# A change to a kernel

A Trainium2 kernel in raw Bass. Each change is traced through the code before it is run; then its result is given, and at the end why.

## The inputs

From the reference program:

~~~python
D_MODEL = 1024
BATCH = 1
SEQ = 256
DEPTH = 1
MIX_W = D_MODEL
HEAD_DIM = 64
ATTN_W = MIX_W // 2
N_ATTN_HEADS = ATTN_W // HEAD_DIM
N_KV_HEADS = 2
KV_W = N_KV_HEADS * HEAD_DIM
WINDOW = 128
BLOCK = 128
RET_W = MIX_W - ATTN_W
N_RET_HEADS = 4
RET_HEAD_DIM = RET_W // N_RET_HEADS
RET_CHUNK = 128
IN_W = ATTN_W + 2 * KV_W + 4 * RET_W
D_FF = 2816
CONV_WIDTH = 3
RMS_EPS = 1e-6
GN_EPS = 1e-6
MASK_VALUE = -1e30
CHUNK = 64
N_HEADS_A = 4
HEAD_DIM_A = 64
WIDTH_A = N_HEADS_A * 2 * HEAD_DIM_A
Q_BLOCK = 128
N_HEADS_B = 8
HEAD_DIM_B = 64
WIDTH_B = N_HEADS_B * HEAD_DIM_B
N_PREV_CHUNKS = 8
REL_CLIP = 128
IN_COLS = 3 * WIDTH_A + 3 * WIDTH_B + 2 * D_MODEL
N_EXPERTS = 32
TOP_K = 4
D_FF_2 = 1024
SWIGLU_ALPHA = 1.702
SWIGLU_LIMIT = 7.0
EXPERT_BLOCK = 128
DEEPNORM_ALPHA = (2 * DEPTH) ** 0.25
DEEPNORM_BETA = (8 * DEPTH) ** -0.25
LN_EPS = 1e-5
_drawn_inputs = setup_inputs
def setup_inputs(seed=0):
    out = dict(first_inputs(seed))
    for name, value in second_inputs(seed + 1).items():
        if name != "x":
            out[name + "_2"] = value
    return out
def setup_inputs(seed=0):
    import zlib
    import numpy as np
    out = dict(_drawn_inputs(seed))
    spreads = {}
    factors = {'mix_post_norm': 2.766,
     'ffn_pre_norm': 2.836,
     'conv_b': 5.997,
     'ffn_post_norm': 4.146,
     'b_gate_2': 8.0,
     'lambda_q1_2': 8.0,
     'lambda_k1_2': 8.0,
     'lambda_q2_2': 64.0,
     'lambda_k2_2': 52.688,
     'subln_w_2': 7.486,
     'rel_bias_2': 8.0,
     'w_branch_b_2': 2.949,
     'ln1_b_2': 2.677,
     'b_router_2': 19.418,
     'b_exp_in_2': 26.366,
     'b_exp_out_2': 8.0,
     'ln2_b_2': 2.85}
    for name, (base, spread) in spreads.items():
        noise = np.random.default_rng([zlib.crc32(name.encode()), seed]).standard_normal(out[name].shape)
        drawn = base * np.exp(spread * noise) if base else spread * noise
        out[name] = __import__('jax').numpy.asarray(drawn.astype(out[name].dtype))
    for name, factor in factors.items():
        out[name] = (out[name] * factor).astype(out[name].dtype)
    return out
~~~

## The kernel

This version passes the check below. Parts that the changes do not touch are left out, as marked.

~~~python
from contextlib import ExitStack
import numpy as np
import concourse.bass as bass
from concourse import mybir
F32 = mybir.dt.float32
BF16 = mybir.dt.bfloat16
I32 = mybir.dt.int32
U32 = mybir.dt.uint32
F32R = mybir.dt.float32r
ALU = mybir.AluOpType
ACT = mybir.ActivationFunctionType
AX = mybir.AxisListType
P = 128
D = 1024
SEQ = 256
T = SEQ // P
KD = D // P
HEAD = 64
# ... lines 19 to 21 left out
E = 32
FE = 1024
XS = 32
XQ = P // XS
QW = D // XQ
TRIO = 3
SLOTS = TRIO * XS
PASSES = -(-SEQ // SLOTS)
TURNS = E + -(-SEQ * 4 // SLOTS) + 1
EARLY = 5
GROUPS = (((0, XS),), ((0, 2 * XS),), ((0, 2 * XS), (2 * XS, XS)))
HALF = 512
KEYS = P + 2 * P
NEG = -1e30
RMS_EPS, GN_EPS, LN_EPS = 1e-6, 1e-6, 1e-5
ALPHA = 2.0 ** 0.25
LAM_INIT = 0.8 - 0.6
ALIBI_HEADS, BAND_HEADS = 4, 8
# ... lines 40 to 51 stand in the diff
    stay[:, IDENT:IDENT + P] = i == j
# ... lines 53 to 55 left out
    stay[:, ONES:ONES + P] = 1.0
# ... lines 57 to 64 stand in the diff
    rel = i + P - k2
# ... lines 66 to 99 left out
aff0 aff1 conv0 conv1 gelu0 gelu1 y0 y1
# ... lines 101 to 107 stand in the diff
    x_dram = ins["x"].rearrange("b (t p) d -> p (b t) d", p=P)
    out_dram = out.rearrange("b (t p) d -> p (b t) d", p=P)
    with ExitStack() as ctx:
# ... lines 111 to 113 left out
        ring_mem = ctx.enter_context(nc.sbuf_tensor("ring_mem", [P, 3 * 4096], F32))
# ... lines 115 to 117 left out
        def splits(*places):
            with ExitStack() as early:
                return [early.enter_context(nc.sbuf_tensor(name, [P, *shape], dt)) for name, dt, *shape in places]
# ... lines 121 to 125 left out
        big_mem = ctx.enter_context(nc.sbuf_tensor("big_mem", [P, KD * 2 * FE + KD * D], F32))
        late = ctx.enter_context(nc.sbuf_tensor("late", [P, T * D], F32))
        x = ctx.enter_context(nc.sbuf_tensor("x", [P, T, D], F32))
        def sb(name, *shape, dt=F32):
            return ctx.enter_context(nc.sbuf_tensor(name, [P, *shape], dt))
        def carve(mem, places):
            at, got = 0, {}
            for name, shape in places:
                n = int(np.prod(shape))
                v = mem[:, at:at + n]
                if len(shape) == 2:
                    v = v.rearrange("p (a b) -> p a b", a=shape[0])
                if len(shape) == 3:
                    v = v.rearrange("p (a b c) -> p a b c", a=shape[0], b=shape[1])
                got[name] = v
                at += n
            assert at <= mem.shape[1], (at, mem.shape)
            return got
        slot = [ring_mem[:, 4096 * i:4096 * (i + 1)] for i in range(3)]
# ... lines 145 to 152 left out
        m1 = carve(big_mem, attn + [
            ("qT", (4, SEQ)), ("kva", (3 * SEQ,)), ("qrT", (4, SEQ)), ("krT", (4, SEQ)), ("vr", (T, HALF)),
            ("catT", (KD, SEQ)), ("ret", (T, HALF)), ("inner", (RET_HEADS, KEYS)), ("gate", (T, HALF)), ("spare", (W_PLACE - GATE_END,)),
            ("qraw", (T, HALF)), ("kraw", (T, HALF)), ("swap", (T, HALF)), ("qrot", (T, HALF)), ("krot", (T, HALF)), ("tab", (TAB1,))])
# ... lines 157 to 162 left out
        m2["tmp"] = m2["score"][:, 0, 0:2 * SEQ].rearrange("p (a n) -> p a n", a=2)
# ... lines 164 to 177 stand in the diff
        back_all = hT[:].rearrange("p k n -> p (k n)").rearrange("p (b n) -> p b n", n=SEQ)
        bc = sb("bc", 4, D)
        stay = sb("stay", STAY)
        stage = sb("stage", 2, P)
        cols = sb("cols", NCOL)
# ... lines 183 to 185 left out
        brow = sb("brow", E)
        router = sb("router", KD, E)
        rows = sb("rows", ROW)
        stat = sb("stat", 64)
        bn = sb("bn", 32)
# ... lines 191 to 196 stand in the diff
        sel = sb("sel", T, E)
        gate = sb("gate", T, E + 1)
        pos = sb("pos", T, E)
        posb = sb("posb", T, E + 1, PASSES + 1)
        ssum = sb("ssum", 8)
# ... lines 202 to 204 left out
        further = sb("further", 2, E + 1, dt=I32)
        key = sb("key", E)
        rank = sb("rank", E)
        turns = sb("turns", E + 1)
        order = sb("order", E + 1, dt=I32)
        rows_dram = nc.dram_tensor("rows_dram", (BAND_HEADS, ROW), F32).ap()
        ident = stay[:, IDENT:IDENT + P]
        aeye = stay[:, AEYE:AEYE + P]
        tri = stay[:, TRI:TRI + P]
        ones = stay[:, ONES:ONES + P]
        ps = ctx.enter_context(nc.psum_tensor("ps", [P, 8, 512], F32))
        block = ctx.enter_context(nc.Block())
        def both(banks):
            return ps[:, banks:banks + 2, :].rearrange("p a b -> p (a b)")
# ... lines 219 to 249 left out
        def _(sp):
            def load(n, src):
# ... lines 252 to 254 left out
                dst = kind[n % 3][:, :src.shape[1], :src.shape[2]]
                sp.dma_start(dst, src).then_inc(s[f"slot{n % 3}_in"], 16)
            sp.dma_start(x[:], x_dram).then_inc(s["x_in"], 16)
# ... lines 258 to 263 stand in the diff
            sp.dma_start(sinks[:], ins["attn_sinks"].partition_broadcast(P).rearrange("p a d -> p (a d)")).then_inc(s["small_in"], 16)
# ... lines 265 to 294 left out
            for c in range(10):
                load(15 + c, w_cols("w_in_2", HALF * c, HALF))
                if c == 2:
                    sp.wait_ge(s["h_tile"], 2 * T)
                    for i, name in enumerate(("ln1_g_2", "ln1_b_2", "ln2_g_2", "ln2_b_2")):
                        sp.dma_start(bc[:, i, :], ins[name].partition_broadcast(P).rearrange("p a d -> p (a d)")).then_inc(s["ln12_in"], 16)
            load(25, w_rows("w_branch_a_2", 0, 4))
# ... lines 302 to 324 stand in the diff
                for k in range(KD):
                    sp.wait_ge(s["gu_part"], KD * others + 1 + k)
                    sp.dma_start(win[:, k, :], win_x[cur, k]).then_inc(win_in[k], 16)
# ... lines 328 to 336 stand in the diff
            pool.wait_ge(s["rows_in"], 16)
            nc.gpsimd.tensor_copy(rows[0:BAND_HEADS, 0:PAD], rows[0:BAND_HEADS, PAD:PAD + 1].broadcast_to([BAND_HEADS, PAD])).then_inc(s["rows_ready"], 1)
            with pool.Fori(0, NF // 2) as j:
                pool.wait_ge(s["hi3"], j + 1)
                nc.gpsimd.tensor_tensor(quarter(w_lo, 3), up_slot[1][:, :, 1, :], quarter(w_hi, 3).bitcast(F32), ALU.subtract).then_inc(s["lo3"], 1)
            pool.wait_ge(s["m2_lo"], 2)
# ... lines 343 to 367 stand in the diff
                    place = place1(t, k) if n == 0 else ps[:, 4 + 2 * t + k // 4, P * (k % 4):P * (k % 4 + 1)]
# ... lines 369 to 433 left out
            def attend(j, lo, hi):
# ... lines 435 to 437 left out
                    turn(j - 1)
# ... lines 439 to 448 stand in the diff
            landed(pe, 1)
# ... lines 450 to 565 left out
# ... lines 566 to 571 stand in the diff
            for i in range(4):
# ... lines 573 to 578 stand in the diff
# ... lines 579 to 646 left out
            for n in range(2):
                landed(pe, 27 + n)
                for t in range(T):
# ... lines 650 to 652 left out
                    if n == 1:
# ... lines 654 to 668 stand in the diff
            mm(ps[:, 5, E:2 * E], tri, sel[:, 1, :], start=False, stop=True)
            mm(ps[:, 5, 2 * E:3 * E], ones, sel[:, 0, :], start=True, stop=False)
# ... lines 671 to 690 stand in the diff
                order_of = list(enumerate(blocks))
                return order_of if k % 2 else order_of[::-1]
            def gu(blocks, landed_all, tokens_all):
                def each(at, m, stationary, weights, start, stop):
                    w = D * m // P
                    bank = 4 + at // XS
                    for q in range(P // m):
                        for f in range(2 if m > XS else 1):
# ... lines 699 to 704 stand in the diff
                    if k == EARLY:
                        pe.wait_ge(s["xT_ready"], tokens_all)
# ... lines 707 to 714 left out
                    last = nc.tensor.transpose(ps[:, 4 + at // XS, P * t:P * (t + 1)], moe["source"][:, b, P * t:P * (t + 1)], ident)
# ... lines 716 to 734 left out
            def combine(b, at, m, nth):
# ... lines 736 to 744 left out
                for half in range(2):
# ... lines 746 to 753 left out
                    if half == 0:
                        pe.wait_ge(s["combined"], 2 * nth + 2)
# ... lines 756 to 763 stand in the diff
# ... lines 764 to 798 left out
            with pe.Fori(0, E) as e:
# ... lines 800 to 809 left out
                with pe.If(extra > 0):
                    with pe.If(extra < 2):
                        one_pass(GROUPS[1], landed_all, load_next)
                    with pe.If(extra > 1):
                        with pe.Fori(0, PASSES) as p:
                            with pe.If(more >= p):
                                one_pass(GROUPS[2], landed_all, load_next)
                            pe.nop()
# ... lines 818 to 823 stand in the diff
        def _(act):
            run = nc.scalar.activation
# ... lines 826 to 831 left out
            def root(place):
                roots[0] += 1
                act.wait_ge(s["square_ready"], roots[0])
                run(place, place, ACT.Sqrt).then_inc(s["root_ready"], 1)
            def norm_roots():
                for t in range(T):
                    root(bn[:, 16 * t + 13:16 * t + 14])
            def squares(src, n):
                for t in range(T):
# ... lines 841 to 851 stand in the diff
# ... lines 852 to 901 left out
# ... lines 902 to 908 stand in the diff
# ... lines 909 to 1002 left out
            for t in range(T):
                act.wait_ge(s["ffn_ps"], t + 1)
# ... lines 1005 to 1010 stand in the diff
                root(bn[:, 16 * t + 13:16 * t + 14])
# ... lines 1012 to 1062 left out
            for i in range(2):
                for g in range(2):
                    c = KD * g + 4 * i
# ... lines 1066 to 1088 stand in the diff
            def a_in(index, at, m):
# ... lines 1090 to 1102 stand in the diff
                sigmoid(base, *blocks[0])
# ... lines 1104 to 1136 left out
        def _(dve):
# ... lines 1138 to 1140 left out
            def link(ins_):
# ... lines 1142 to 1155 stand in the diff
                    tok = slice(P * t, P * (t + 1))
                    v.scalar_tensor_tensor(hT_lo[:, k, tok], place1(t, k), cols[:, PRE2 + k:PRE2 + k + 1],
                                           hT_hi[:, k, tok].bitcast(F32), ALU.mult, ALU.subtract).then_inc(s["hT_lo"], 1)
            def tile_low2(t):
                for q in range(2):
                    dve.wait_ge(s["tile_hi"], 6 + 2 * t + q + 1)
                    four = (slice(4 * q, 4 * q + 4), slice(P * t, P * (t + 1)))
                    v.tensor_tensor(hT_lo[:, four[0], four[1]], ps[:, 4 + 2 * t + q, :].rearrange("p (k n) -> p k n", k=4),
                                    hT2_hi[:, four[0], four[1]].bitcast(F32), ALU.subtract).then_inc(s["hT_lo"], 1)
# ... lines 1165 to 1176 left out
            def squared(place, scale, eps):
                powers[0] += 1
                v.tensor_scalar(place, place, scale, eps, ALU.mult, ALU.add).then_inc(s["square_ready"], 1)
                return powers[0]
            def inverted(place, n):
                dve.wait_ge(s["root_ready"], n)
                link(v.reciprocal(place, place))
            def normed(n, t, vec):
# ... lines 1185 to 1214 stand in the diff
                us = usum[:, u, :].rearrange("p (i m t) -> p i m t", i=4, m=2)
                dve.wait_ge(s["scores_ps"], u + 1)
                raw = ps[:, b:b + 2, 0:KEYS]
                if u < 8:
                    bias = m1["tab"][:, MASK1:MASK1 + KEYS] if u < 4 else m2["alibi"][:, u - 4, :]
# ... lines 1220 to 1260 left out
            rms_h(0, 2)
# ... lines 1262 to 1268 stand in the diff
            dve.wait_ge(s["small_in"], 16 * 11)
# ... lines 1270 to 1317 left out
            def low_up(j, b):
                dve.wait_ge(s[f"hi{b}"], j + 1)
# ... lines 1320 to 1325 stand in the diff
                v.tensor_tensor(x[:, t, :], x[:, t, :], h[:, t, :], ALU.add).then_inc(s["post_ready"], 1)
# ... lines 1327 to 1331 left out
                v.tensor_scalar(h[:, t, :], x[:, t, :], r, None, ALU.mult).then_inc(s["h_tile"], 1)
# ... lines 1333 to 1377 left out
            def low(p):
# ... lines 1379 to 1400 stand in the diff
                link(v.tensor_tensor(lamv[:, 2 * i, :], lamv[:, 2 * i, :], lamv[:, 2 * i + 1, :], ALU.mult))
# ... lines 1402 to 1414 left out
            for m in range(KD):
                dve.wait_ge(s["gates_ready"], 2 if m < 4 else 4)
                dve.wait_ge(s["branch_ps"], m + 1)
                v.tensor_tensor(mergedT[:, m, :], ps[:, 2 + m % 2, 0:SEQ], m2["gateT"][:, m, :], ALU.mult)
# ... lines 1419 to 1440 stand in the diff
            v.tensor_scalar(ssum[:, 0:T], top[:, :, 0], -1.0, None, ALU.mult).then_inc(s["own_dve"], 1)
            for t in range(T):
                last = v.max_index(topi[:, t, :], top[:, t, :], lg[:, t, :])
# ... lines 1444 to 1456 stand in the diff
            link(v.tensor_tensor(weight, weight, sel[:], ALU.mult))
            link(v.tensor_reduce(ssum[:, 2:4], weight, AX.X, ALU.add))
            link(v.reciprocal(ssum[:, 4:6], ssum[:, 2:4]))
            v.tensor_tensor(weight, weight, ssum[:, 4:6].unsqueeze(2).broadcast_to([P, T, E]), ALU.mult).then_inc(s["gates_done"], 1)
            dve.wait_ge(s["gates_done"], 1)
            v.memset(gate[:, :, E:E + 1], 0.0)
            v.memset(posb[:, :, E:E + 1, :], -1.0)
# ... lines 1464 to 1469 stand in the diff
                at, n = (0, TRIO - 1) if i == 0 else (TRIO - 1, PASSES - 1)
                whole = [P, E, n]
                steps = stay[:, IOTA + step:IOTA + step * n + 1:step].unsqueeze(1).broadcast_to(whole)
# ... lines 1473 to 1476 left out
            v.tensor_copy(further[:], cnt[:]).then_inc(s["counts_ready"], 1)
            dve.wait_ge(s["counts_ready"], 1)
            def pick(e, p):
                for t in range(T):
                    last = v.tensor_scalar(moe["picks"][:, t, :], stay[:, IOTA:IOTA + SLOTS], where(t, e, p), None, ALU.is_equal)
                last.then_inc(s["picks_ready"], 1)
# ... lines 1483 to 1489 left out
                    last = v.tensor_scalar(moe["source"][:, b, P * t:P * (t + 1)].rearrange("p (z m) -> p z m", m=m), copies, where(t, e, p),
                                           gate[:, t, bass.ds(e, 1)], ALU.is_equal, ALU.mult)
# ... lines 1492 to 1506 left out
                v.tensor_scalar(own, stay[:, bass.ds(OWN + e, 1)].broadcast_to([P, 2 * XS]), 0.0, None, ALU.is_equal).then_inc(s["own_ready"], 1)
            def output(at, m):
                w = D * m // P
                v.tensor_copy(moe["y"][:, KD * at:KD * at + w], ps[:, 4 + at // XS, 0:w]).then_inc(s["y_ready"], 1)
            base_reg, turn_reg, early_reg = (dve.alloc_register("dve_" + z) for z in ("base", "turn", "early"))
# ... lines 1512 to 1526 stand in the diff
# ... lines 1527 to 1529 left out
            v.tensor_copy(order[:], turns[:]).then_inc(s["order_ready"], 1)
# ... lines 1531 to 1557 left out
            with dve.Fori(0, E) as e:
# ... lines 1559 to 1583 left out
# ... lines 1584 to 1590 stand in the diff
        "ln1_b_2", "w_router_2", "b_router_2", "w_exp_in_2", "b_exp_in_2", "w_exp_out_2", "b_exp_out_2", "ln2_g_2", "ln2_b_2"]
def kernel(**inputs):
# ... lines 1593 to 1595 left out
    arrays, ins = {}, {}
# ... lines 1597 to 1599 left out
        ins[name] = nc.dram_tensor("in_" + name, a.shape, F32, kind="ExternalInput").ap()
# ... lines 1601 to 1604 left out
~~~

## The check

Each version is built for the chip and then run in the instruction-level simulator with its race detector on. The run must end, and the outputs must be finite and agree with the reference within bounds. A version can fail by a data race, a semaphore race, a deadlock, NaN or inf, wrong values, a read of memory that it has not written, or a refusal by the build. The simulator fills memory that was never written with NaN and refuses most reads of bytes that still belong to an earlier tile.

## Change 1, to the kernel above

~~~diff
--- before.py
+++ after.py
@@ -40,12 +40,12 @@
 REL = 128
 PAD = REL
 ROW = PAD + 2 * REL + 1
-IDENT, AEYE, FLIP, TRI, ONES, IOTA, OWN, EXPI, RANKS = 0, 128, 256, 384, 512, 640, 736, 769, 801
-STAY = 833
+IDENT, AEYE, FLIP, TRI, ONES, IOTA, OWN, EXPI, RANKS, FOLD = 0, 128, 256, 384, 512, 640, 736, 769, 801, 833
+STAY = 865
 MASK1, DECAY, ROTQ, ROTK = 0, KEYS, KEYS + 4 * KEYS, KEYS + 4 * KEYS + 512
 TAB1 = KEYS + 4 * KEYS + 1024
-TAP0, TAP1, PRE1, PRE2, BGATE, TAP2, CBIAS = 0, 44, 88, 96, 104, 120, 164
-NCOL = 208
+TAP0, TAP1, PRE1, PRE2, BGATE, TAP2, CBIAS, LN1G, LN1B = 0, 44, 88, 96, 104, 120, 164, 208, 216
+NCOL = 224
 def tables():
     i, j = np.arange(P)[:, None], np.arange(P)[None, :]
     stay = np.zeros((P, STAY), np.float32)
@@ -57,8 +57,9 @@
     stay[:, IOTA:IOTA + SLOTS] = np.arange(SLOTS)[None, :]
     stay[:, OWN:OWN + E + 1] = np.where(i < 3 * E, i % E - np.arange(E + 1)[None, :], 1)
     stay[:, EXPI:EXPI + E] = np.arange(E)[None, :]
-    stay[:, RANKS] = E - 1
-    stay[:, RANKS + 1:RANKS + E] = 13 * (np.arange(E - 1)[None, :] + 29) % (E - 1)
+    stay[:, RANKS:RANKS + 2] = E - 1, E - 2
+    stay[:, RANKS + 2:RANKS + E] = 13 * (np.arange(E - 2)[None, :] + 26) % (E - 2)
+    stay[:, FOLD:FOLD + E] = i % E == np.arange(E)[None, :]
     t1 = np.zeros((P, TAB1), np.float32)
     k2 = np.arange(SEQ)[None, :]
     t1[:, MASK1:MASK1 + P] = np.where(j <= i, 0.0, NEG)
@@ -101,7 +102,7 @@
 slot_used gates_ready branch_ps merged_ready out_ps
 rows_ready logits_ps sel_ready gates_done gateT_ps gateT_ready rank_ps counts_ready bias_zeroed bias_split gateT_zeroed
 h1_ready final_ready out_done
-own_ready picks_ready gather_ps xT_ready order_ready
+x_tile part_ps part_ready fold_ready fold_ps const_ready own_ready picks_ready gather_ps xT_ready order_ready
 gu_part gu_early g_ready u_ready gu_ready sig_ready a_ready aT_ps aT_ready source_ready back_ps back_ready y_part y_early y_ready combined
 """.split()
 def program(nc, ins, out):
@@ -164,14 +165,17 @@
         at = sum(int(np.prod(m2[n].shape[1:])) for n in ("score", "turned", "qaT", "kaT", "va", "qbT", "kbT", "vb", "gateT"))
         toep_flipped = big_mem[:, at:at + BAND_HEADS * SEQ].rearrange("p (h k) -> p h k", h=BAND_HEADS)
         moe = carve(ring_mem, [
-            ("bias", (2 * FE + D,)), ("gateT", (SEQ,)), ("own", (XS,)), ("picks", (T, SLOTS)),
-            ("source", (2, SEQ)), ("xT", (KD, SLOTS)), ("g", (TRIO * QW,)), ("sig", (TRIO * QW,)), ("u", (TRIO * QW,)),
-            ("a", (TRIO * QW,)), ("y", (TRIO * QW,)), ("pairs", (E, E))])
+            ("xT", (KD, SLOTS)), ("g", (TRIO * QW,)), ("sig", (TRIO * QW,)), ("u", (TRIO * QW,)),
+            ("a", (TRIO * QW,)), ("y", (TRIO * QW,)), ("pairs", (E, E)), ("part", (SEQ,)), ("chosen", (T, 4 * E))])
+        moe |= carve(slot[2], [
+            ("bias", (2 * FE + D,)), ("gateT", (SEQ,)), ("own", (XS,)), ("picks", (T, SLOTS)), ("source", (2, SEQ))])
+        assert sum(int(np.prod(moe[z].shape[1:])) for z in ("xT", "g", "sig", "u", "a", "y", "pairs", "part", "chosen")) <= 2 * 4096
         h = sb("h", T, D)
         hT_lo, = splits(("hT_lo", F32R, KD, SEQ))
         hT = sb("hT", KD, SEQ)
         mergedT = late[:].rearrange("p (k n) -> p k n", k=KD)
-        h1 = late[:].rearrange("p (t d) -> p t d", t=T)
+        h1 = h
+        last_h = late[:].rearrange("p (t d) -> p t d", t=T)
         bias_parts = moe["bias"].bitcast(BF16).rearrange("p (n z) -> p n z", z=2)[:, 0:2 * FE, 1]
         own = moe["own"].bitcast(BF16)
         aT_all = x[:].rearrange("p t d -> p (t d)")
@@ -191,6 +195,8 @@
         usum = sb("usum", 12, 16)
         lam = sb("lam", 8)
         lg = sb("lg", T, E)
+        lg_const = sb("lg_const", 2, E)
+        lg_shift = sb("lg_shift", T, E)
         top = sb("top", T, 8)
         topi = sb("topi", T, 8, dt=U32)
         topf = sb("topf", T, 8)
@@ -258,6 +264,8 @@
             sp.dma_start(stage[0:88, 0, :], cw[0:88]).then_inc(s["cols_in"], 16)
             sp.dma_start(stage[PRE1:PRE1 + 8, 0, :], ins["mix_pre_norm"][0].rearrange("(f p) -> f p", p=P)).then_inc(s["cols_in"], 16)
             sp.dma_start(stage[PRE2:PRE2 + 8, 0, :], ins["ffn_pre_norm"][0].rearrange("(f p) -> f p", p=P)).then_inc(s["cols_in"], 16)
+            sp.dma_start(stage[88:96, 1, :], ins["ln1_g_2"][0].rearrange("(f p) -> f p", p=P)).then_inc(s["cols_in"], 16)
+            sp.dma_start(stage[96:104, 1, :], ins["ln1_b_2"][0].rearrange("(f p) -> f p", p=P)).then_inc(s["cols_in"], 16)
             for n, (c0, w) in enumerate(mix1_cols[:3]):
                 load(n, w_cols("w_in", c0, w))
             sp.dma_start(m1["tab"], ins["tab_mix1"]).then_inc(s["tab1_in"], 16)
@@ -302,23 +310,20 @@
             load(26, w_rows("w_branch_b_2", 0, 4))
             for n in range(2):
                 load(27 + n, w_cols("w_out_2", HALF * n, HALF))
+            sp.wait_ge(s["bias_zeroed"], 1)
+            for part in range(3):
+                sp.dma_start(moe["bias"][E * part:E * (part + 1), 0:2 * FE], ins["b_exp_in_2"][0]).then_inc(s["bias_in"], 16)
+            sp.dma_start(moe["bias"][0:E, 2 * FE:], ins["b_exp_out_2"][0]).then_inc(s["bias_in"], 16)
             sp.wait_ge(s["merged_ready"], KD)
             for k in range(KD):
                 sp.dma_start(win[:, k, :], win_x[0, k]).then_inc(win_in[k], 16)
             for k in range(KD):
                 sp.dma_start(wout[:, k, :], wout_x[0, k]).then_inc(wout_in[k], 16)
-            sp.wait_ge(s["bias_zeroed"], 1)
-            for part in range(3):
-                sp.dma_start(moe["bias"][E * part:E * (part + 1), 0:2 * FE], ins["b_exp_in_2"][0]).then_inc(s["bias_in"], 16)
-            sp.dma_start(moe["bias"][0:E, 2 * FE:], ins["b_exp_out_2"][0]).then_inc(s["bias_in"], 16)
             sp.wait_ge(s["counts_ready"], 1)
             done = sp.alloc_register("sp_done")
             sp.reg_mov(done, 0)
-            sp.wait_ge(s["order_ready"], 1)
-            with sp.Fori(1, E) as e:
-                before = sp.value_load(order[0:1, bass.ds(e - 1, 1)], min_val=0, max_val=E - 1)
-                more = sp.value_load(further[0:1, 1, bass.ds(before, 1)], min_val=0, max_val=PASSES - 1)
-                cur = sp.value_load(order[0:1, bass.ds(e, 1)], min_val=0, max_val=E - 1)
+            def expert(before, cur):
+                more = sp.value_load(further[0:1, 1, before], min_val=0, max_val=PASSES - 1)
                 sp.reg_add(done, done, more)
                 others = sp.snap(done, min_val=0, max_val=2 * TURNS)
                 sp.reg_add(done, done, 1)
@@ -328,9 +333,14 @@
                 for k in range(KD):
                     sp.wait_ge(s["y_part"], KD * others + 1 + k)
                     sp.dma_start(wout[:, k, :], wout_x[cur, k]).then_inc(wout_in[k], 16)
+            expert(slice(0, 1), 1)
+            sp.wait_ge(s["order_ready"], 1)
+            with sp.Fori(2, E) as e:
+                before = sp.value_load(order[0:1, bass.ds(e - 1, 1)], min_val=0, max_val=E - 1)
+                expert(bass.ds(before, 1), sp.value_load(order[0:1, bass.ds(e, 1)], min_val=0, max_val=E - 1))
             for t in range(T):
                 sp.wait_ge(s["final_ready"], t + 1)
-                sp.dma_start(out_dram[:, t, :], h[:, t, :]).then_inc(s["out_done"], 16)
+                sp.dma_start(out_dram[:, t, :], last_h[:, t, :]).then_inc(s["out_done"], 16)
             sp.wait_ge(s["out_done"], 16 * T)
         @block.gpsimd
         def _(pool):
@@ -343,25 +353,22 @@
             for p in range(2, 40):
                 pool.wait_ge(s["m2_hi"], p + 1)
                 nc.gpsimd.tensor_tensor(split_piece(w2_lo, p), piece(p), split_piece(w2_hi, p).bitcast(F32), ALU.subtract).then_inc(s["m2_lo"], 1)
-            pool.wait_ge(s["out_ps"], T)
+            pool.wait_ge(s["branch_ps"], KD)
             nc.gpsimd.memset(moe["bias"], 0.0).then_inc(s["bias_zeroed"], 1)
             nc.gpsimd.memset(moe["gateT"], 0.0).then_inc(s["gateT_zeroed"], 1)
         @block.tensor
         def _(pe):
             mm = nc.tensor.matmul
-            def to_hT(n, src):
-                if n == 0:
-                    pe.wait_ge(s["h_ready"], 1)
-                else:
-                    pe.wait_ge(s["h1_ready"], T)
+            def to_hT():
+                pe.wait_ge(s["h_ready"], 1)
                 for k in range(KD):
                     for t in range(T):
                         last = nc.tensor.transpose(ps[:, k // 2, 256 * (k % 2) + P * t:256 * (k % 2) + P * (t + 1)],
-                                                   src[:, t, P * k:P * (k + 1)], ident)
+                                                   h[:, t, P * k:P * (k + 1)], ident)
                     if k % 2:
                         last.then_inc(s["hT_ps"], 1)
-                pe.wait_ge(s["hT_act"], 4 * (n + 1))
-                pe.wait_ge(s["hT_dve"], 4 * (n + 1))
+                pe.wait_ge(s["hT_act"], 4)
+                pe.wait_ge(s["hT_dve"], 4)
             def turn_tile(n, t):
                 pe.wait_ge(s["h_tile"], T * n + t + 1)
                 for k in range(KD):
@@ -439,10 +446,10 @@
                 if lo <= j < hi:
                     scores(j)
             pe.wait_ge(s["tab_stay_in"], 16)
-            pe.wait_ge(s["cols_in"], 16 * 6)
+            pe.wait_ge(s["cols_in"], 16 * 8)
             nc.tensor.transpose(ps[:, 4, 0:TAP2], stage[0:TAP2, 0, :], ident[0:TAP2, 0:TAP2])
             nc.tensor.transpose(ps[:, 4, TAP2:NCOL], stage[0:NCOL - TAP2, 1, :], ident[0:NCOL - TAP2, 0:NCOL - TAP2]).then_inc(s["cols_ps"], 1)
-            to_hT(0, h)
+            to_hT()
             def w_tile(n):
                 return lambda k, c: cols8[n % 3][:, k, P * c:P * (c + 1)]
             proj_T(0, 0, w_tile(0), 0)
@@ -566,6 +573,8 @@
             for k in range(NF - 4, NF):
                 last = down(k, 1)
             last.then_inc(s["ffn_ps"], 1)
+            pe.wait_ge(s["fold_ready"], 1)
+            mm(ps[:, 7, 0:2 * E], ones, lg_const[:].rearrange("p a e -> p (a e)"), start=True, stop=True).then_inc(s["fold_ps"], 1)
             turn_tile(1, 0)
             pe.wait_ge(s["toep_in"], 16)
             pe.wait_ge(s["post_ready"], 2 * T)
@@ -573,6 +582,7 @@
                 last = mm(ps[:, i, :], stay[:, FLIP:FLIP + P], toep_flipped[:, 2 * i:2 * i + 2, :], start=True, stop=True)
                 if i % 2:
                     last.then_inc(s["toep_ps"], 1)
+            pe.wait_ge(s["const_ready"], 1)
             turn_tile(1, 1)
             def split_T(n, bank, waits):
                 pe.wait_ge(s["proj_act"], waits)
@@ -654,15 +664,29 @@
                         last.then_inc(s["out_ps"], 1)
                 if n == 0:
                     last.then_inc(s["slot_used"], 1)
-            to_hT(1, h1)
+            for t in range(T):
+                pe.wait_ge(s["x_tile"], t + 1)
+                for k in range(KD):
+                    last = nc.tensor.transpose(ps[:, 4 + 2 * t + k // 4, P * (k % 4):P * (k % 4 + 1)], x[:, t, P * k:P * (k + 1)], ident)
+                    if k % 4 == 3:
+                        last.then_inc(s["hT_ps"], 1)
+            def residual(t, n):
+                pe.wait_ge(s["h1_ready"], t + 1)
+                mm(ps[:, 2 * t + n, :], aeye, h1[:, t, HALF * n:HALF * (n + 1)], start=True, stop=False, skip_group_check=True)
+            residual(0, 0)
             pe.wait_ge(s["router_in"], 16)
-            for t in range(T):
-                for k in range(KD):
-                    last = mm(ps[:, 4, E * t:E * (t + 1)], hT[:, k, P * t:P * (t + 1)], router[:, k, :], start=(k == 0), stop=(k == KD - 1))
+            pe.wait_ge(s["hT_act"], 8)
+            for k in range(KD):
+                q = k % XQ
+                last = mm(ps[XS * q:XS * (q + 1), 4, 0:SEQ], router[:, k, :], hT[:, k, :], start=(k < XQ), stop=(k >= XQ))
+            last.then_inc(s["part_ps"], 1)
+            residual(0, 1)
+            pe.wait_ge(s["part_ready"], 1)
+            for t in range(T):
+                last = mm(ps[:, 6, E * t:E * (t + 1)], moe["part"][:, P * t:P * (t + 1)], stay[:, FOLD:FOLD + E], start=True, stop=True)
             last.then_inc(s["logits_ps"], 1)
-            for t in range(T):
-                for n in range(2):
-                    mm(ps[:, 2 * t + n, :], aeye, h1[:, t, HALF * n:HALF * (n + 1)], start=True, stop=False, skip_group_check=True)
+            for n in range(2):
+                residual(1, n)
             pe.wait_ge(s["sel_ready"], 1)
             mm(ps[:, 5, 0:E], tri, sel[:, 0, :], start=True, stop=True)
             mm(ps[:, 5, E:2 * E], ones, sel[:, 0, :], start=True, stop=False)
@@ -671,20 +695,21 @@
             mm(ps[:, 5, 2 * E:3 * E], ones, sel[:, 1, :], start=False, stop=True).then_inc(s["rank_ps"], 1)
             pe.wait_ge(s["gates_done"], 1)
             for t in range(T):
-                last = nc.tensor.transpose(ps[0:E, 6, P * t:P * (t + 1)], gate[:, t, 0:E], ident)
+                last = nc.tensor.transpose(ps[0:E, 4, P * t:P * (t + 1)], gate[:, t, 0:E], ident)
             last.then_inc(s["gateT_ps"], 1)
-            pe.wait_ge(s["gateT_ready"], 1)
-            pe.wait_ge(s["bias_in"], 16 * 4)
-            for t in range(T):
-                for n in range(2):
-                    mm(ps[:, 2 * t + n, :], moe["gateT"][:, P * t:P * (t + 1)], moe["bias"][:, 2 * FE + HALF * n:2 * FE + HALF * (n + 1)],
-                       start=False, stop=False, skip_group_check=True)
+            def bias_out():
+                pe.wait_ge(s["gateT_ready"], 1)
+                pe.wait_ge(s["bias_in"], 16 * 4)
+                for t in range(T):
+                    for n in range(2):
+                        mm(ps[:, 2 * t + n, :], moe["gateT"][:, P * t:P * (t + 1)], moe["bias"][:, 2 * FE + HALF * n:2 * FE + HALF * (n + 1)],
+                           start=False, stop=False, skip_group_check=True)
             bias_gu = bias_parts.rearrange("p (f n) -> p f n", f=2)
-            def gather(lo, hi):
+            def gather(lo, hi, bank=7):
                 for k in range(lo, hi):
                     c = SLOTS * (k % EARLY)
                     for t in range(T):
-                        last = mm(ps[:, 7, c:c + SLOTS], h1[:, t, P * k:P * (k + 1)], moe["picks"][:, t, :], start=(t == 0), stop=(t == T - 1))
+                        last = mm(ps[:, bank, c:c + SLOTS], h1[:, t, P * k:P * (k + 1)], moe["picks"][:, t, :], start=(t == 0), stop=(t == T - 1))
                 if hi in (EARLY, KD):
                     last.then_inc(s["gather_ps"], 1)
             def in_turn(blocks, k):
@@ -699,6 +724,8 @@
                             out = ps[m * q:m * (q + 1), bank + f, :] if m > XS else ps[m * q:m * (q + 1), bank, :].rearrange("p (f n) -> p f n", f=2)
                             last = mm(out, stationary, weights[:, f, w * q:w * (q + 1)] if m > XS else weights[:, :, w * q:w * (q + 1)], start=start, stop=stop)
                     return last
+                if len(blocks) > 1:
+                    pe.wait_ge(s["xT_ready"], tokens_all)
                 for at, m in blocks:
                     each(at, m, own[:, 0:m], bias_gu, True, False)
                 for k in range(KD):
@@ -756,8 +783,8 @@
             pe.sem_inc(s["combined"], 1)
             pe.wait_ge(s["picks_ready"], 1)
             gather(0, EARLY)
-            pe.wait_ge(s["xT_ready"], 1)
-            gather(EARLY, KD)
+            gather(EARLY, KD, 6)
+            pe.wait_ge(s["gateT_ready"], 1)
             pe.wait_ge(s["counts_ready"], 1)
             pe.wait_ge(s["bias_split"], 3)
             base_reg, turn_reg = pe.alloc_register("pe_base"), pe.alloc_register("pe_turn")
@@ -818,6 +845,9 @@
                         pe.nop()
                     pe.nop()
                 pe.nop()
+                with pe.If(e < 1):
+                    bias_out()
+                pe.nop()
                 pe.reg_mov(extra_reg, next_extra)
                 pe.reg_mov(more_reg, next_more)
         @block.scalar
@@ -841,11 +871,10 @@
                     last = run(h[:, t, :], src(t), ACT.Square, accum_out=stat[:, 2 * n + t:2 * n + t + 1])
                     last.then_inc(s["sq_done"], 1)
                 root(stat[:, 2 * n:2 * n + 2])
-            def act_hT(n, scale):
+            def act_hT(scale):
                 for k in (0, 1, 4, 5):
-                    act.wait_ge(s["hT_ps"], 4 * n + k // 2 + 1)
-                    sc = 1.0 if scale is None else cols[:, scale + k:scale + k + 1]
-                    run(hT[:, k, :], ps[:, k // 2, SEQ * (k % 2):SEQ * (k % 2 + 1)], ACT.Copy, scale=sc).then_inc(s["hT_act"], 1)
+                    act.wait_ge(s["hT_ps"], k // 2 + 1)
+                    run(hT[:, k, :], ps[:, k // 2, SEQ * (k % 2):SEQ * (k % 2 + 1)], ACT.Copy, scale=cols[:, scale + k:scale + k + 1]).then_inc(s["hT_act"], 1)
             def tile_high(t):
                 each = PER_BANK[t]
                 for k in range(KD):
@@ -902,7 +931,7 @@
             act.wait_ge(s["x_in"], 16)
             squares(lambda t: x[:, t, :], 0)
             act.wait_ge(s["cols_ready"], 1)
-            act_hT(0, PRE1)
+            act_hT(PRE1)
             copied(1, two(m1["qT"], 0), ps[:, 0, :])
             copied(2, two(m1["qT"], 2), ps[:, 1, :])
             act.wait_ge(s["rows_ready"], 1)
@@ -1005,6 +1034,8 @@
                 run(h[:, t, :], both(2 * t), ACT.Square, accum_out=stat[:, 6 + t:7 + t]).then_inc(s["sq_done"], 1)
                 root(stat[:, 6 + t:7 + t])
                 if t == 1:
+                    act.wait_ge(s["fold_ps"], 1)
+                    run(lg_const[:].rearrange("p a e -> p (a e)"), ps[:, 7, 0:2 * E], ACT.Copy).then_inc(s["const_ready"], 1)
                     act.dma_start(m2["alibi"], ins["tab_alibi"]).then_inc(s["tab2_in"], 16)
                     act.wait_ge(s["post_ready"], 2 * T)
                     tile_high2(0)
@@ -1066,23 +1097,33 @@
                     v = m2["gateT"][:, c:c + 4, :].rearrange("p a b -> p (a b)")
                     run(v, v, ACT.Sigmoid).then_inc(s["gates_ready"], 1)
             nc.scalar.preload_act_table(ACT.Sqrt)
-            norm_roots()
-            act_hT(1, None)
+            def raw_hT(t, half):
+                act.wait_ge(s["hT_ps"], 4 + 2 * t + half + 1)
+                run(hT[:, 4 * half:4 * half + 4, P * t:P * (t + 1)], ps[:, 4 + 2 * t + half, :].rearrange("p (k n) -> p k n", k=4),
+                    ACT.Copy).then_inc(s["hT_act"], 1)
+            root(bn[:, 13:14])
+            raw_hT(0, 0)
+            raw_hT(0, 1)
+            raw_hT(1, 0)
+            root(bn[:, 29:30])
+            raw_hT(1, 1)
+            act.wait_ge(s["part_ps"], 1)
+            run(moe["part"], ps[:, 4, 0:SEQ], ACT.Copy).then_inc(s["part_ready"], 1)
             nc.scalar.preload_act_table(ACT.Exp)
             act.wait_ge(s["own_dve"], 2)
             for t in range(T):
                 run(gate[:, t, 0:E], lg[:, t, :], ACT.Exp, bias=ssum[:, t:t + 1]).then_inc(s["own_act"], 1)
             act.wait_ge(s["gateT_zeroed"], 1)
             act.wait_ge(s["gateT_ps"], 1)
-            run(moe["gateT"][0:E, :], ps[0:E, 6, 0:SEQ], ACT.Copy).then_inc(s["gateT_ready"], 1)
+            run(moe["gateT"][0:E, :], ps[0:E, 4, 0:SEQ], ACT.Copy).then_inc(s["gateT_ready"], 1)
             def part(name, at, m):
                 return moe[name][:, KD * at:KD * at + D * m // P]
             def sigmoid(index, at, m):
                 act.wait_ge(s["g_ready"], index + 1)
                 run(part("sig", at, m), part("g", at, m), ACT.Sigmoid, scale=1.702).then_inc(s["sig_ready"], 1)
-            def tokens_in(lo, hi, n):
+            def tokens_in(lo, hi, n, bank=7):
                 act.wait_ge(s["gather_ps"], n)
-                run(moe["xT"][:, lo:hi, :].rearrange("p k m -> p (k m)"), ps[:, 7, 0:(hi - lo) * SLOTS], ACT.Copy).then_inc(s["xT_ready"], 1)
+                run(moe["xT"][:, lo:hi, :].rearrange("p k m -> p (k m)"), ps[:, bank, 0:(hi - lo) * SLOTS], ACT.Copy).then_inc(s["xT_ready"], 1)
             def back_in(index, b, at):
                 act.wait_ge(s["back_ps"], index + 1)
                 run(back_all[:, b, :], ps[:, 4 + at // XS, 0:SEQ], ACT.Copy).then_inc(s["back_ready"], 1)
@@ -1090,13 +1131,13 @@
                 w = D * m // P
                 act.wait_ge(s["aT_ps"], index + 1)
                 run(aT_all[:, KD * at:KD * at + w], ps[:, 5, :] if m > XS else ps[:, 4 + at // XS, SEQ:SEQ + QW], ACT.Copy).then_inc(s["aT_ready"], 1)
-            act.wait_ge(s["counts_ready"], 1)
-            nc.scalar.preload_act_table(ACT.Sigmoid)
             base_reg, turn_reg = act.alloc_register("act_base"), act.alloc_register("act_turn")
             act.reg_mov(base_reg, 0)
             act.reg_mov(turn_reg, 0)
             tokens_in(0, EARLY, 1)
-            tokens_in(EARLY, KD, 2)
+            tokens_in(EARLY, KD, 2, 6)
+            act.wait_ge(s["counts_ready"], 1)
+            nc.scalar.preload_act_table(ACT.Sigmoid)
             def one_pass(blocks):
                 base = act.snap(base_reg, min_val=0, max_val=2 * TURNS)
                 turn = act.snap(turn_reg, min_val=0, max_val=2 * TURNS)
@@ -1142,14 +1183,11 @@
                 links[0] += 1
                 ins_.then_inc(chain, 1)
                 dve.wait_ge(chain, links[0])
-            def dve_hT(n, scale):
+            def dve_hT(scale):
                 for k in (2, 3, 6, 7):
-                    dve.wait_ge(s["hT_ps"], 4 * n + k // 2 + 1)
+                    dve.wait_ge(s["hT_ps"], k // 2 + 1)
                     src = ps[:, k // 2, SEQ * (k % 2):SEQ * (k % 2 + 1)]
-                    if scale is None:
-                        v.tensor_copy(hT[:, k, :], src).then_inc(s["hT_dve"], 1)
-                    else:
-                        v.tensor_scalar(hT[:, k, :], src, cols[:, scale + k:scale + k + 1], None, ALU.mult).then_inc(s["hT_dve"], 1)
+                    v.tensor_scalar(hT[:, k, :], src, cols[:, scale + k:scale + k + 1], None, ALU.mult).then_inc(s["hT_dve"], 1)
             def tile_low(t):
                 for k in range(KD):
                     dve.wait_ge(s["tile_hi"], 2 * t + k // PER_BANK[t] + 1)
@@ -1185,30 +1223,19 @@
                 r = stat[:, n + t:n + t + 1]
                 inverted(r, squared(r, 1.0 / D, RMS_EPS))
                 link(v.scalar_tensor_tensor(h[:, t, :], both(2 * t), r, bc[:, vec, :], ALU.mult, ALU.mult))
-            def layer_norm(dst, src, g, b, ready, before, between=None):
-                mv = [bn[:, 16 * t + 12:16 * t + 14] for t in range(T)]
-                taken = {}
-                def moments(t):
-                    st = bn[:, 16 * t:16 * t + 12].rearrange("p (a c) -> p a c", a=2)
+            def layer_norm(dst, src, g, b, ready, before, between=lambda t: None):
+                for t in range(T):
+                    before(t)
+                    mv, st = bn[:, 16 * t + 12:16 * t + 14], bn[:, 16 * t:16 * t + 12].rearrange("p (a c) -> p a c", a=2)
                     for a in range(2):
                         last = v.bn_stats(st[:, a, :], src(t)[:, HALF * a:HALF * (a + 1)])
                     link(last)
-                    link(v.bn_aggr(mv[t], bn[:, 16 * t:16 * t + 12]))
-                    taken[t] = squared(mv[t][:, 1:2], 1.0, LN_EPS)
-                def scaled(t, place):
-                    inverted(mv[t][:, 1:2], taken[t])
-                    link(v.scalar_tensor_tensor(place[:, t, :], src(t), mv[t][:, 0:1], bc[:, g, :], ALU.subtract, ALU.mult))
-                def shifted(t, place):
-                    return v.scalar_tensor_tensor(dst[:, t, :], place[:, t, :], mv[t][:, 1:2], bc[:, b, :], ALU.mult, ALU.add)
-                place = dst if between is None else between
-                for t in range(T):
-                    before(t)
-                    if t and between is not None:
-                        shifted(0, place).then_inc(ready, 1)
-                    moments(t)
-                    scaled(t, place)
-                    if t or between is None:
-                        shifted(t, place).then_inc(ready, 1)
+                    link(v.bn_aggr(mv, bn[:, 16 * t:16 * t + 12]))
+                    taken = squared(mv[:, 1:2], 1.0, LN_EPS)
+                    between(t)
+                    inverted(mv[:, 1:2], taken)
+                    link(v.scalar_tensor_tensor(dst[:, t, :], src(t), mv[:, 0:1], bc[:, g, :], ALU.subtract, ALU.mult))
+                    v.scalar_tensor_tensor(dst[:, t, :], dst[:, t, :], mv[:, 1:2], bc[:, b, :], ALU.mult, ALU.add).then_inc(ready, 1)
             def softmax(u):
                 b = 4 + 2 * (u % 2)
                 sc = m1["score"][:, u % 2, :].rearrange("p (m c) -> p m c", m=2)
@@ -1262,7 +1289,7 @@
             dve.wait_ge(s["cols_ps"], 1)
             v.tensor_copy(cols[:], ps[:, 4, 0:NCOL]).then_inc(s["cols_ready"], 1)
             dve.wait_ge(s["cols_ready"], 1)
-            dve_hT(0, PRE1)
+            dve_hT(PRE1)
             dve.wait_ge(s["proj_ps"], 3)
             v.tensor_copy(m1["kva"], both(2)[:, 0:3 * SEQ]).then_inc(s["kva_ready"], 1)
             dve.wait_ge(s["tab1_in"], 16)
@@ -1320,6 +1347,15 @@
                 v.tensor_tensor(quarter(w_lo, b), up_slot[b // 2][:, :, b % 2, :], quarter(w_hi, b).bitcast(F32), ALU.subtract).then_inc(s[f"lo{b}"], 1)
             for q in range(3):
                 low_up(0, q)
+            dve.wait_ge(s["router_in"], 16)
+            weighted = m1["spare"][:, 0:2 * KD * E].rearrange("p (a k e) -> p a k e", a=2, k=KD)
+            for a, c0 in enumerate((LN1G, LN1B)):
+                last = v.tensor_tensor(weighted[:, a], router[:], cols[:, c0:c0 + KD].unsqueeze(2).broadcast_to([P, KD, E]), ALU.mult)
+            link(last)
+            for a in range(2):
+                last = v.tensor_reduce(lg_const[:, a, :], weighted[:, a].rearrange("p k e -> p e k"), AX.X, ALU.add)
+            link(last)
+            v.tensor_copy(router[:], weighted[:, 0]).then_inc(s["fold_ready"], 1)
             for t in range(T):
                 dve.wait_ge(s["sq_done"], 3 + 2 * t)
                 normed(2, t, 0)
@@ -1379,22 +1415,12 @@
                 dve.wait_ge(s["m2_hi"], p + 1)
                 v.tensor_tensor(split_piece(w2_lo, p), piece(p), split_piece(w2_hi, p).bitcast(F32), ALU.subtract).then_inc(s["m2_lo"], 1)
             low(0)
-            for t in range(T):
+            def ffn_in(t):
                 dve.wait_ge(s["sq_done"], 7 + t)
                 normed(6, t, 1)
                 v.tensor_tensor(h[:, t, :], x[:, t, :], h[:, t, :], ALU.add).then_inc(s["post_ready"], 1)
                 dve.wait_ge(s["post_ready"], T + t + 1)
-                mv, st = bn[:, 16 * t + 12:16 * t + 14], bn[:, 16 * t:16 * t + 12].rearrange("p (a c) -> p a c", a=2)
-                for a in range(2):
-                    last = v.bn_stats(st[:, a, :], h[:, t, HALF * a:HALF * (a + 1)])
-                link(last)
-                link(v.bn_aggr(mv, bn[:, 16 * t:16 * t + 12]))
-                taken_t = squared(mv[:, 1:2], 1.0, LN_EPS)
-                if t == 1:
-                    tile_low2(0)
-                inverted(mv[:, 1:2], taken_t)
-                link(v.scalar_tensor_tensor(h[:, t, :], h[:, t, :], mv[:, 0:1], bc[:, 2, :], ALU.subtract, ALU.mult))
-                v.scalar_tensor_tensor(h[:, t, :], h[:, t, :], mv[:, 1:2], bc[:, 3, :], ALU.mult, ALU.add).then_inc(s["h_tile"], 1)
+            layer_norm(h, lambda t: h[:, t, :], 2, 3, s["h_tile"], ffn_in, lambda t: tile_low2(0) if t else None)
             tile_low2(1)
             low(1)
             for i in range(2):
@@ -1419,22 +1445,29 @@
                 link(v.tensor_tensor(m2["tmp"][:, m % 2, :], ps[:, 2 + m % 2, SEQ:2 * SEQ], m2["gateT"][:, KD + m, :], ALU.mult))
                 v.tensor_tensor(mergedT[:, m, :], mergedT[:, m, :], m2["tmp"][:, m % 2, :], ALU.add).then_inc(s["merged_ready"], 1)
             dve.wait_ge(s["ln12_in"], 64)
+            dve.wait_ge(s["bias_in"], 16 * 4)
+            for n in range(3):
+                r = slice(E, 2 * E) if n == 0 else slice(2 * E, 3 * E)
+                if n == 2:
+                    dve.wait_ge(s["bias_split"], 2)
+                rest = moe["bias"][r, 0:2 * FE]
+                v.tensor_tensor(rest, rest, bias_parts[r, :], ALU.subtract).then_inc(s["bias_split"], 1)
             def mixed_in(t):
                 dve.wait_ge(s["out_ps"], t + 1)
-                link(v.scalar_tensor_tensor(x[:, t, :], h[:, t, :], ALPHA, both(2 * t), ALU.mult, ALU.add))
-            layer_norm(h1, lambda t: x[:, t, :], 0, 1, s["h1_ready"], mixed_in, x)
-            dve_hT(1, None)
-            def bias_rest(*steps):
-                dve.wait_ge(s["bias_in"], 16 * 4)
-                for n in steps:
-                    r = slice(E, 2 * E) if n == 0 else slice(2 * E, 3 * E)
-                    if n == 2:
-                        dve.wait_ge(s["bias_split"], 2)
-                    rest = moe["bias"][r, 0:2 * FE]
-                    v.tensor_tensor(rest, rest, bias_parts[r, :], ALU.subtract).then_inc(s["bias_split"], 1)
-            bias_rest(0)
+                v.scalar_tensor_tensor(x[:, t, :], h[:, t, :], ALPHA, both(2 * t), ALU.mult, ALU.add).then_inc(s["x_tile"], 1)
+                dve.wait_ge(s["x_tile"], t + 1)
+            layer_norm(h1, lambda t: x[:, t, :], 0, 1, s["h1_ready"], mixed_in)
+            dve.wait_ge(s["const_ready"], 1)
+            shift = ssum[:, 6:8]
+            link(v.tensor_tensor(shift, bn[:, 12:32:16], bn[:, 13:32:16], ALU.mult))
+            link(v.tensor_tensor(lg_const[:, 1, :], lg_const[:, 1, :], brow[:], ALU.add))
+            for t in range(T):
+                last = v.scalar_tensor_tensor(lg_shift[:, t, :], lg_const[:, 0, :], shift[:, t:t + 1], lg_const[:, 1, :], ALU.mult, ALU.subtract)
+            link(last)
             dve.wait_ge(s["logits_ps"], 1)
-            link(v.tensor_tensor(lg[:], ps[:, 4, 0:T * E].rearrange("p (t e) -> p t e", t=T), brow[:].unsqueeze(1).broadcast_to([P, T, E]), ALU.add))
+            for t in range(T):
+                last = v.scalar_tensor_tensor(lg[:, t, :], ps[:, 6, E * t:E * (t + 1)], bn[:, 16 * t + 13:16 * t + 14], lg_shift[:, t, :], ALU.mult, ALU.subtract)
+            link(last)
             for t in range(T):
                 last = v.max(top[:, t, :], lg[:, t, :])
             link(last)
@@ -1444,13 +1477,13 @@
             link(last)
             link(v.tensor_copy(topf[:], topi[:]))
             expi = stay[:, EXPI:EXPI + E]
-            for t in range(T):
-                last = v.tensor_scalar(sel[:, t, :], expi, topf[:, t, 0:1], None, ALU.is_equal)
+            chosen = moe["chosen"].rearrange("p t (c e) -> p t c e", c=4)
+            for t in range(T):
+                last = v.tensor_tensor(chosen[:, t], expi.unsqueeze(1).broadcast_to([P, 4, E]), topf[:, t, 0:4].unsqueeze(2).broadcast_to([P, 4, E]), ALU.is_equal)
             link(last)
-            for c in range(1, 4):
-                for t in range(T):
-                    last = v.scalar_tensor_tensor(sel[:, t, :], expi, topf[:, t, c:c + 1], sel[:, t, :], ALU.is_equal, ALU.add)
-                link(last)
+            for t in range(T):
+                last = v.tensor_reduce(sel[:, t, :], chosen[:, t].rearrange("p c e -> p e c"), AX.X, ALU.add)
+            link(last)
             dve.sem_inc(s["sel_ready"], 1)
             dve.wait_ge(s["own_act"], 3)
             weight = gate[:, :, 0:E]
@@ -1464,6 +1497,10 @@
             dve.wait_ge(s["rank_ps"], 1)
             link(v.scalar_tensor_tensor(pos[:], ps[:, 5, 0:T * E].rearrange("p (t e) -> p t e", t=T), 1.0, sel[:], ALU.add, ALU.mult))
             link(v.tensor_scalar(posb[:, :, 0:E, 0], pos[:], -1.0, None, ALU.add))
+            dve.wait_ge(s["gates_done"], 1)
+            for t in range(T):
+                last = v.tensor_scalar(moe["picks"][:, t, :], stay[:, IOTA:IOTA + SLOTS], posb[:, t, 0:1, 0], None, ALU.is_equal)
+            last.then_inc(s["picks_ready"], 1)
             v.memset(cnt[:], 0.0)
             link(v.tensor_copy(tokens[:], ps[:, 5, 2 * E:3 * E]))
             for i, step in enumerate((1, TRIO)):
@@ -1512,15 +1549,14 @@
             for r in (base_reg, turn_reg, early_reg):
                 dve.reg_mov(r, 0)
             own_row(0, 0)
-            pick(0, 0)
             for p in range(1, PASSES):
                 link(v.tensor_scalar(posb[:, :, 0:E, p], pos[:], -1.0 - SLOTS * p, None, ALU.add))
-            bias_rest(1, 2)
             pairs = moe["pairs"]
             across = lambda row: row.unsqueeze(1).broadcast_to([P, E, E])
             down = lambda row: row.unsqueeze(2).broadcast_to([P, E, E])
             link(v.scalar_tensor_tensor(key[:], tokens[:], float(E), stay[:, EXPI:EXPI + E], ALU.mult, ALU.subtract))
-            link(v.memset(key[:, 0:1], -2.0 * E))
+            v.memset(key[:, 0:1], -2.0 * E)
+            link(v.memset(key[:, 1:2], -1.5 * E))
             link(v.tensor_tensor(pairs, across(key[:]), down(key[:]), ALU.is_gt))
             link(v.tensor_reduce(rank[:], pairs, AX.X, ALU.add))
             link(v.tensor_tensor(pairs, across(rank[:]), down(stay[:, RANKS:RANKS + E]), ALU.is_equal))
@@ -1584,7 +1620,7 @@
                 dve.nop()
                 dve.reg_mov(cur_reg, following_e)
             every = dve.snap(base_reg, min_val=1, max_val=2 * TURNS)
-            layer_norm(h, lambda t: both(2 * t), 2, 3, s["final_ready"], lambda t: dve.wait_ge(s["combined"], 2 * every + 1))
+            layer_norm(last_h, lambda t: both(2 * t), 2, 3, s["final_ready"], lambda t: dve.wait_ge(s["combined"], 2 * every + 1))
 _INS = ["x", "mix_pre_norm", "w_in", "attn_sinks", "w_out", "mix_post_norm", "ffn_pre_norm", "w_up", "conv_w", "conv_b",
         "w_down", "ffn_post_norm", "ln_in_g_2", "ln_in_b_2", "w_in_2", "b_gate_2", "lambda_q1_2", "lambda_k1_2",
         "lambda_q2_2", "lambda_k2_2", "subln_w_2", "rel_bias_2", "w_branch_a_2", "w_branch_b_2", "w_out_2", "ln1_g_2",
~~~

### Trace

1. Hunks in order.
- Tables: FOLD columns 833..864, RANKS with two fixed entries, LN1G/LN1B (NCOL 224).
- New semaphores: x_tile, part_ps, part_ready, fold_ready, fold_ps, const_ready.
- `moe` is recarved: bias, gateT, own, picks and source in slot[2], the rest in slots 0 and 1. `h1 = h`; `last_h` takes `late`. lg_const and lg_shift are added.
- SP: two stage DMAs, earlier bias DMAs, and expert 1 fetched before `order_ready`.
- Pool: memsets wait on branch_ps.
- PE: fold matmul (bank 7), transposes of raw x (banks 4-7), router partials (bank 4), logits (bank 6), gateT (bank 4), second gather (bank 6), bias_out inside the expert loop.
- ACT: raw_hT, a part copy, tokens_in from bank 6.
- DVE: router folding, one layer_norm form, lg arithmetic, chosen, early picks, key[1].

2. Columns. Transpose 2 takes `stage[0:NCOL - TAP2, 1, :]`, now 104 rows; rows 88..95 and 96..103 come from the two new DMAs. They land in cols 208..215 and 216..223, matching LN1G and LN1B. `cols_in` rises from 6 to 8 increments of 16, with two DMAs added. The copy still takes 0:NCOL.

3. Recarving. Slot 2: 3072+256+32+192+512 = 4064 of 4096. Slots 0 and 1: 768+5*768+1024+256+256 = 6144 of 8192. Can Pool's memset of bias hit live weights? Loads 27 and 28 go to slots 0 and 1; load 26 (26 % 3 = 2) is the last in slot 2, read by the branch matmuls. Pool waits `branch_ps` = KD, and MATMULs complete in program order by the Trainium skill's TensorE page, so load 26 has been read. Part and chosen are written only after PE passes the out projection.

4. Could the bias chain deadlock? SP issues 27 and 28, then waits bias_zeroed, which needs branch_ps 8. DVE produces merged tiles 0..7 before it waits `bias_in` 64. No edge returns from bias_in to the branch. DVE then splits n=0 (rows 32..63), n=1 (64..95), and n=2 after bias_split reaches 2; PE's wait of 3 is met.

5. weighted uses 512 words of `m1["spare"]`; its size, GATE_END and other occupants of those bytes stand in left-out lines, as does where router is loaded. Printed: `dve.wait_ge(s["router_in"], 16)` precedes the read, link precedes the reduction, and router is overwritten only after weighted is complete. PE multiplies ones by lg_const after fold_ready; ACT rewrites lg_const only after fold_ps. PE waits const_ready before turn_tile(1,1), which takes banks 6 and 7, so the read of bank 7 is finished. ACT's wait on fold_ps depends on an already queued PE instruction, with no cycle.

6. Layer norm 1. For t=0 DVE writes x, increments x_tile and waits on it; PE transposes into banks 4,5. ACT order is root(0), raw(0,0), raw(0,1), raw(1,0), root(1), raw(1,1). raw(1,0) waits hT_ps 7, which needs x_tile 2, which needs t=0's normalisation, whose root came earlier. At t=1 DVE needs root(1), after raw(1,0); x_tile 2 is already given by then. hT_ps counts 5,6,7,8 equal 4+2t+half+1. h[:, t] is read by mixed_in before layer_norm overwrites it, and x_tile orders them.

7. Router banks. PE waits `hT_act` 8 = 4 early + 4 raw, so banks 4..7 are read out. k=0..3 start quadrants 0..3 of bank 4, k=4..7 accumulate there; the Trainium skill's PSUM page makes groups in different quadrants independent. ACT copies [128,256] to part after part_ps. Meanwhile PE writes bank 1, another bank. Fold: part.T times (i % 32 == e) sums the four quadrants into bank 6. Each t's result is a single start/stop matmul, so clearing bits between them loses nothing.

8. Values. lg = raw*rstd - (c0*mean*rstd - c1 - brow), exactly the logits of (x-mean)*rstd*g+b. `bn[:, 12:32:16]` is columns 12 and 28; 13:32:16 is 13 and 29, already inverted. shift is ssum 6:8, apart from 0:6. const_ready precedes the use of lg_const. chosen compares 4 indices with 32 ids and reduces over c: the same 0/1 sum.

9. Gathers. picks uses posb[:, t, 0:1, 0], linked beforehand; picks_ready becomes 1 and the later pick(0,0) is gone. Does gather into bank 6 collide with DVE's read of logits? That read is linked well before picks_ready. Could the first pass overwrite bank 6 while ACT copies xT from it? One block of 32 uses bank 4 and one of 64 uses banks 4,5. Only GROUPS[2] reaches bank 6, and `len(blocks) > 1` waits xT_ready first. gateT in bank 4 is guarded by PE's wait on gateT_ready. Bank 5's ranks are read before counts_ready.

10. Expert order. Other keys are at least -31; key[1] = -48 and key[0] = -64, giving ranks 30 and 31. RANKS starts 31, 30, then 13*(n+26) % 30 for n=0..29, a permutation because gcd(13,30)=1. Thus order[0]=0 and order[1]=1, agreeing with SP's literal `expert(slice(0, 1), 1)`. Its further read is behind counts_ready; the loop resumes at e=2, and `done` keeps the same sums.

11. bias_out. It runs at e=0 with start=False on banks 0..3, whose bits the residual matmuls set. DVE reads them only after combined reaches 2*every+1, later on PE's in-order matmul stream. gateT's zero rows and bias's rows above 32 come from the memsets.

12. Final output. last_h overlays mergedT, whose last readers are the out matmuls; SP now stores last_h after final_ready. h1 in h stays intact for gathers. The SBUF growth is 32+16+64+64 words, 704 bytes; the total cannot be formed from printed lines.

13. No printed line yields a fault. The riskiest new access is the bank 6 gather against the first pass; the xT_ready wait for two blocks closes it. The remaining doubt is the bytes under spare and the place of the router load, both unprinted. The forecast is a pass.

Verdict before the run: it passes the check (chance of passing: 72 in 100).

### Result

The version passed the check.

## Why change 1 passed

A near version failed with a semaphore race:

~~~text
SemaphoreRace: PE (I-527) waits for semaphore $103 cols_in >= 96, which can be met by SP (I-53) (incremented it to 32), Activation (I-3294) (incremented it to 48), SP (I-54) (incremented it to 64), Activation (I-3295) (incremented it to 80), SP (I-55) (incremented it to 96) and also by SP (I-54) (incremented it to 64), Activation (I-3295) (incremented it to 80), SP (I-55) (incremented it to 96), SP (I-56) (incremented it to 112), SP (I-57) (incremented it to 128): on hardware the wait may pass after either.
~~~

From that version to this one:

~~~diff
--- before.py
+++ after.py
@@ -447,5 +447,5 @@
                     scores(j)
             pe.wait_ge(s["tab_stay_in"], 16)
-            pe.wait_ge(s["cols_in"], 16 * 6)
+            pe.wait_ge(s["cols_in"], 16 * 8)
             nc.tensor.transpose(ps[:, 4, 0:TAP2], stage[0:TAP2, 0, :], ident[0:TAP2, 0:TAP2])
             nc.tensor.transpose(ps[:, 4, TAP2:NCOL], stage[0:NCOL - TAP2, 1, :], ident[0:NCOL - TAP2, 0:NCOL - TAP2]).then_inc(s["cols_ps"], 1)
@@ -1356,5 +1356,5 @@
                 last = v.tensor_reduce(lg_const[:, a, :], weighted[:, a].rearrange("p k e -> p e k"), AX.X, ALU.add)
             link(last)
-            v.tensor_tensor(router[:], weighted[:, 0], weighted[:, 0], ALU.max).then_inc(s["fold_ready"], 1)
+            v.tensor_copy(router[:], weighted[:, 0]).then_inc(s["fold_ready"], 1)
             for t in range(T):
                 dve.wait_ge(s["sq_done"], 3 + 2 * t)
~~~

The place that could most easily break is the count on `cols_in`. The change adds two DMAs, `stage[88:96, 1, :]` and `stage[96:104, 1, :]`, each adding 16, to a semaphore that already collected six such increments from two queues, so the total becomes 128. PE must have every one of the eight before it transposes `stage`. `pe.wait_ge(s["cols_in"], 16 * 8)` asks for the full total, so only one set of increments can meet it.

The near version kept `16 * 6`. The message says that `cols_in >= 96` can be met by I-53, I-3294, I-54, I-3295 and I-55, or instead by a set holding I-56 and I-57, which reach 112 and 128. Likely those two are the added loads. With 96 reached while a load is still out, either transpose could read rows of `stage` not yet landed, depending on which load is out. The rule comes from the message; the Trainium skill's DMA page agrees, since the writes of different DMAs are not ordered with each other and a partial sum does not tell which have landed. In the kernel before the change, `16 * 6` was the full total of six DMAs.

The other differing line, `ALU.max` of a value with itself against `v.tensor_copy`, gives the same values, and the message does not concern it.

The trace in hindsight. The forecast was right. Step 2 decided it: `cols_in` rises "from 6 to 8 increments of 16, with two DMAs added", and 8 × 16 = 128 is the full total, though the step did not say why a lower threshold would be unsafe. Recounted: 4064 of 4096 words in slot 2, 6144 of 8192 in the other two, 704 bytes of growth, `hT_ps` 5 to 8, ranks 30 and 31. Steps 5 and 12 rested on left-out lines: the size and sharing of `spare`, the place of the `router` load, and the SBUF total. The pass settles those doubts for the build and the simulator; a chip was not run.

To carry over. When a change adds DMAs to a semaphore that several DMAs share, check that every wait meant to cover them asks for the new full total, because a lower value can be met by a different subset, unless the increments it leaves out are ordered after the wait or after the increments it counts.
